# A change to a kernel

A Trainium2 kernel in raw Bass. Each change is traced through the code before it is run; then its result is given, and at the end why.

## The inputs

From the reference program:

~~~python
D_MODEL = 2048
BATCH = 1
SEQ = 256
DEPTH = 1
D_MIX = D_MODEL
NSA_HEADS = 8
NSA_KV_HEADS = 2
NSA_GROUP = NSA_HEADS // NSA_KV_HEADS
NSA_HEAD_DIM = 128
NSA_WIDTH = NSA_HEADS * NSA_HEAD_DIM
NSA_KV_WIDTH = NSA_KV_HEADS * NSA_HEAD_DIM
CMP_BLOCK = 32
CMP_STRIDE = 16
SLC_BLOCK = 64
SLC_TOP_N = 16
WINDOW = 512
SLC_QBLK = 64
WIN_QBLK = 128
RWKV_WIDTH = D_MIX - NSA_WIDTH
RWKV_HEAD_DIM = 64
RWKV_HEADS = RWKV_WIDTH // RWKV_HEAD_DIM
DECAY_LORA = 64
AAA_LORA = 64
SHIFT_COLS = 3 * RWKV_WIDTH + DECAY_LORA + AAA_LORA
NUM_BUCKETS = 32
MAX_DISTANCE = 1024
NORM_EPS = 1e-6
RWKV_GN_EPS = 64e-5
COL_Q = NSA_WIDTH
COL_KV = 6 * NSA_KV_WIDTH
COL_GATE = 3 * NSA_HEADS
COL_ZA = NSA_WIDTH
COL_ZB = RWKV_WIDTH
IN_COLS = COL_Q + COL_KV + COL_GATE + COL_ZA + SHIFT_COLS + COL_ZB
DEPTH_2 = 2
CHUNK = 64
Q_BLOCK = 128
N_MIXERS = 4
EPS = 1e-6
NEG_INF = -1e30
A_WIDTH = D_MODEL
A_HEADS = 16
A_HEAD_DIM = A_WIDTH // (2 * A_HEADS)
T5_BUCKETS = 32
T5_MAX_DIST = 128
B_HEADS = 4
def setup_inputs(seed=0):
    out = dict(first_inputs(seed))
    for name, value in second_inputs(seed + 1).items():
        if name != "x":
            out[name + "_2"] = value
    return out
def setup_inputs(seed=0):
    import zlib
    import numpy as np
    out = dict(_drawn_inputs(seed))
    spreads = {}
    factors = {'cmp_pos_k': 8.0,
     'rwkv_ln_b': 2.71,
     'a_qk_g_2': 5.78,
     'a_lambda_2': 5.82,
     'a_subln_g_2': 7.053,
     'b_gate_bias_2': 3.388,
     'b_out_g_2': 7.303}
    for name, (base, spread) in spreads.items():
        noise = np.random.default_rng([zlib.crc32(name.encode()), seed]).standard_normal(out[name].shape)
        drawn = base * np.exp(spread * noise) if base else spread * noise
        out[name] = __import__('jax').numpy.asarray(drawn.astype(out[name].dtype))
    for name, factor in factors.items():
        out[name] = (out[name] * factor).astype(out[name].dtype)
    return out
~~~

## The kernel

This version passes the check below. Parts that the changes do not touch are left out, as marked.

~~~python
import math
from contextlib import ExitStack
import numpy as np
import concourse.bass as bass
from concourse import mybir
F32 = mybir.dt.float32
F32R = mybir.dt.float32r
ACT = mybir.ActivationFunctionType
ALU = mybir.AluOpType
AX = mybir.AxisListType.X
P = 128
S = 256
NT = S // P
D = 2048
KT = D // P
PIECES = 4
HEAD, LATE = 4, 10
KP = KT // PIECES
NEG = -1e30
# ... lines 20 to 24 left out
T2_Q, T2_K, T2_G, T2_V = 0, 16, 32, 48
T3_Q, T3_K, T3_LR, T3_G, T3_V = 0, 8, 16, 32, 48
NCMP, OWN = 15, 7
CMP_BLOCK, CMP_STRIDE = 32, 16
NSA_H, DIFF_H = 8, 16
# ... lines 30 to 32 left out
K_ID, K_ONE, K_BLK, K_LOW, K_UP, K_UPI, K_LV1T, K_LV = 0, 128, 256, 384, 512, 640, 768, 896
# ... lines 34 to 50 left out
    for lv in range(5):
        b, j = 2 << lv, np.arange(LQ_W[lv])[None, :]
        col = j if lv < ODD else j // b * 2 * b + b + j % b
# ... lines 54 to 57 left out
    for tt in range(NT):
        end = np.arange(NCMP) * CMP_STRIDE + CMP_BLOCK - 1
# ... lines 60 to 62 left out
    return np.concatenate([np.asarray(c, np.float32) for c in cols], axis=1)
# ... lines 64 to 67 left out
    return np.concatenate([halves, whole], axis=1).astype(np.float32)
def half_sums(k, pe, n, rows, out, sq, first, last):
    at = K_WIN2 + 62 - 2 * n
# ... lines 71 to 85 left out
def view(ap, dims):
    return bass.AP(ap.tensor, ap.offset, [list(ap.ap[0])] + [list(d) for d in dims])
# ... lines 88 to 93 left out
def semaphores(nc, ctx, prefix, names):
    sems = [ctx.enter_context(nc.semaphore(f"{prefix}_{n}")) for n in names.split()]
    def clear():
        nums = sorted(s.num for s in sems)
        while nums:
            n = 1
            while n < len(nums) and nums[n] == nums[0] + n:
                n += 1
            nc.gpsimd.sem_clear(range(nums[0], nums[0] + n))
            nums = nums[n:]
    ctx.callback(clear)
    return sems
def sbuf(nc, ctx, name, shape, dt=F32):
    return ctx.enter_context(nc.sbuf_tensor(name, shape, dt))
RAW, RING, LEAD = 6, 4, 3
ODD = 2
CW = 256
# ... lines 111 to 124 left out
def arranged(w, plan, head=0):
    order = piece_order(plan, head)
    out = np.zeros((len(order), P, PIECE), np.float32)
    for i, (c, q) in enumerate(order):
        kind, at, width = plan[c]
        k0, nk, c0, n = part(kind, width, q)
# ... lines 131 to 134 left out
def tiles(kind, col, n):
    return [(kind if WIDE else "T", (col + CW * j,), CW) for j in range(n)]
def one_tile(kind, col):
    return [(kind if WIDE else "T", (col,), P)]
def toks(col, n):
    if LONG:
        return [("V", (col + 2 * CW * j,), 2 * CW) for j in range(n // 2)]
    return [("tok", (col + CW * j,), CW) for j in range(n)]
class Gemm:
    def __init__(self, k, weights, plan, places, final, head=0):
        self.k, self.weights, self.following, self.head = k, weights, None, head
        self.chunks = [dict(kind=kind, width=width, dst=dst, after=after)
                       for (kind, _, width), (dst, after) in zip(plan, places, strict=True)]
        self.p0, self.c0 = k.pieces, k.chunks
# ... lines 149 to 155 left out
        self.starts, at = [], 0
        for c, _ in self.order:
# ... lines 158 to 160 left out
        self.units, self.sums, self.firsts, self.out = [], [], [], []
        for n, c in enumerate(self.chunks):
# ... lines 163 to 165 left out
            done = (k.evac_a, a + 1) if by == "act" else (k.evac_d, d + 1)
# ... lines 167 to 178 left out
    def end(self, c):
        return self.starts[self.last[c] + 1] if self.last[c] + 1 < self.n else self.slots
# ... lines 181 to 184 left out
        _, nk, _, n = part(self.chunks[c]["kind"], self.chunks[c]["width"], q)
        return nk * n
    def bank(self, c, u=0):
        return self.k.ps[:, c if 2 <= c < self.head else G_BANK + (self.units[c] + u) % 2, :]
    def free(self, pe, c, u=0):
        n = self.units[c] + u - 2
        if n >= 0 and not 2 <= c < self.head:
            pe.wait_ge(*self.k.released[n])
    def load(self, e, upto):
        k = self.k
        while self.loaded < min(upto, self.n):
            i = self.loaded
            p, m = self.p0 + i, self.elements(i)
            if p >= RAW:
                e.wait_ge(k.lo_made, p - RAW + 1)
            e.dma_start(k.raw[:, p % RAW, 0:m], self.weights[i, :, 0:m]).then_inc(k.raw_in[p % RAW], 16)
            self.loaded += 1
# ... lines 202 to 212 left out
    def piece(self, pe, i):
        k, p, (c, q) = self.k, self.p0 + i, self.order[i]
        spec = self.chunks[c]
        kind, w = spec["kind"], spec["width"]
        k0, nk, _, n = part(kind, w, q)
# ... lines 218 to 224 left out
        if kind == "V":
            for tt in range(NT):
                if q == 0 and tt:
                    self.free(pe, c, tt)
                ts, os = slice(tt * P, tt * P + P), self.bank(c, tt)
# ... lines 230 to 241 left out
        for kk in range(nk if kind != "V" else 0):
# ... lines 243 to 262 left out
            else:
                o = self.bank(c)
                for tt in range(NT):
# ... lines 266 to 268 left out
                    ts = slice(tt * P, tt * P + P)
# ... lines 270 to 274 left out
    def done(self, e, c, u=None):
        k, spec = self.k, self.chunks[c]
        if u == 0 and spec["kind"] == "V":
            e.wait_ge(k.tok_half, self.firsts[c] + 1)
        elif u is not None and spec["kind"] == "W":
            e.wait_ge(k.piece_used, self.p0 + self.first[c] + 2 * u + 2)
        else:
            e.wait_ge(k.piece_used, self.p0 + self.last[c] + 1)
    def pe(self, pe, first=0, upto=None):
        for i in range(first, self.n if upto is None else upto):
            yield from self.piece(pe, i)
    def act(self, act, evac, made=0, first=0, upto=None):
        return self.side(lambda g, i: g.hi(act, i), evac, made, first, upto)
    def dve(self, dve, evac, made=0, first=0, upto=None):
# ... lines 289 to 293 left out
        kind = self.chunks[c]["kind"]
# ... lines 295 to 297 left out
        elif i in self.last:
            evac(c, int(kind == "V"))
    def side(self, split, evac, made, first, upto):
        for i in range(first, self.n if upto is None else upto):
# ... lines 302 to 311 left out
            end = self.starts[i + 1] if i + 1 < self.n else self.slots
# ... lines 313 to 319 left out
def merged(slots, stages, at, s0=0):
    n = 0
    for s, _ in enumerate(slots, s0):
# ... lines 323 to 326 left out
def advance(steps, n):
    for _ in range(n):
        next(steps)
def drained(steps):
    for _ in steps:
        pass
def scaled_evac(k, g, dve, c, u):
    spec = g.chunks[c]
# ... lines 335 to 351 left out
def token_evac(k, g, act, c, u):
    spec = g.chunks[c]
# ... lines 354 to 364 left out
def woven(slots, stages, at, s0=0):
    n = 0
    for s, _ in enumerate(slots, s0):
# ... lines 368 to 374 left out
    now = at[FINISHED] + NSA_WAIT
# ... lines 376 to 379 left out
    for _ in range(NSA_H):
# ... lines 381 to 383 left out
class SparseMixer:
# ... lines 385 to 394 left out
        self.sc = ar[:, 0:2304].rearrange("p (b r n) -> p b r n", b=3, r=2)
# ... lines 396 to 412 left out
    def loads(self, sp, g, products, last, done):
# ... lines 414 to 416 left out
        for par in range(2):
# ... lines 418 to 422 left out
        parts = skewed_parts(k, sp, self.bias, 0, NSA_H, self.bi)
# ... lines 424 to 434 left out
    def pe_stages(self, pe):
        k = self.k
        ident = k.con[:, K_ID:K_ID + P]
# ... lines 438 to 444 left out
        def turned(n):
            pe.wait_ge(self.hr, 2)
            pe.transpose(k.ps[:, 4 + n, 256:256 + 2 * NCMP], self.hidt[self.own[n], :],
                         ident[self.own[n], self.own[n]]).then_inc(self.hd, 1)
# ... lines 449 to 464 left out
        def turn(h):
            pe.wait_ge(self.nrm, 4 * h + 4)
            if h:
                pe.wait_ge(self.pte, h)
            for br in range(2):
                for b in range(3):
                    mm = pe.transpose(k.ps[:, 2 + br, b * P:(b + 1) * P],
                                      self.sc[:, h % 3, br, b * P:(b + 1) * P], ident)
            mm.then_inc(self.tpd, 1)
# ... lines 474 to 489 left out
        for tt in range(NT):
# ... lines 491 to 517 left out
        for tt in range(NT):
# ... lines 519 to 549 left out
    def act_stages(self, act):
        k, nc = self.k, self.k.nc
        def exps(h):
            act.wait_ge(self.nm2, 2 * h + 2)
            for br in range(2):
                for tt in range(NT):
                    rows = slice(P, 3 * P) if tt else slice(0, P)
# ... lines 557 to 569 left out
        for tt in range(NT):
# ... lines 571 to 626 left out
    def dve_stages(self, dve):
# ... lines 628 to 630 left out
        def before(h):
# ... lines 632 to 634 left out
            for tt in range(NT):
                rows = slice(P, 3 * P) if tt else slice(0, P)
# ... lines 637 to 640 left out
            for tt in range(NT):
                rows = slice(P, 3 * P) if tt else slice(0, P)
# ... lines 643 to 645 left out
        def after(h):
# ... lines 647 to 652 left out
            for br in range(2):
                for tt in range(NT):
                    rows = slice(P, 3 * P) if tt else slice(0, P)
# ... lines 656 to 676 left out
        for tt, n in enumerate((OWN, NCMP)):
# ... lines 678 to 702 left out
        for tt in range(NT):
# ... lines 704 to 743 left out
FINISHED = -7
# ... lines 745 to 750 left out
def first_plan():
    def rows(base, hh):
        return tiles("W", C_ZA + (8 + base + 4 * hh) * P, 2)
    out = one_tile("T", C_ZA + 32 * P)
# ... lines 755 to 769 left out
def stage_slots(g):
    end = g.end
    at = [end(0) + 14, end(0) + 17, end(0) + 22]
    for hh in range(2):
        c = R_RVK + 6 * hh
        now = max(at[-1] + 2, end(c) + 2)
        at.append(now)
        waits = (end(c + 1), 0, 0, 0, end(c + 2), end(c + 3), 0, 0, 0, end(c + 4), 0, 0, 0, end(c + 5), 0, 0, 0)
        for after, gap in zip(waits, PREPARE_GAPS[hh]):
# ... lines 779 to 784 left out
        for _ in range(4):
# ... lines 786 to 790 left out
def first_layer(k, a, g, xt, following):
    nc = k.nc
    con = k.con
    ident, one, blk = (con[:, c:c + P] for c in (K_ID, K_ONE, K_BLK))
# ... lines 795 to 799 left out
    pre, va, vb = ar[0:16, 6936:7064], ar[0:81, 7064:7192], ar[0:B_END, 7192:7320]
# ... lines 801 to 805 left out
    rows = k.proj[:, 62:64, :].rearrange("p j t -> p (j t)")
# ... lines 807 to 831 left out
    def tok(t, ch, u, par):
        at = ch * 512 + u * P + 64 * par
# ... lines 834 to 868 left out
    def bank(par, y):
        return k.ps[:, 2 * par + y, :]
    def side_bank(par):
        return k.ps[:, 4 + par, :]
    at = stage_slots(g)
    late = nsa_slots(at)
    with ExitStack() as ctx:
# ... lines 876 to 884 left out
        tr, gd, tp, hi, lo, sq, ms, rt, rs, dg, bc, tr2, vec, rb, rbc = semaphores(
# ... lines 886 to 903 left out
        def spread_out(pe, done):
            for u in range(4):
                rows = slice(32 * u, 32 * u + 32)
# ... lines 907 to 1472 left out
        with nc.Block(no_gpsimd_drain=True) as block:
            @block.sync
            def _(sp):
# ... lines 1476 to 1491 left out
                products, done = (sum(s <= at[n] for s in g.starts) + LEAD + RAW - 1 for n in (FINISHED - 4, FINISHED))
# ... lines 1493 to 1496 left out
            def _(pool):
                nc.gpsimd.memset(tn[32:33, :], NEG).then_inc(neg, 1)
                def load(dst, src, sem, n):
                    pool.dma_start(dst, src).then_inc(sem, 16)
                    n[0] += 16
# ... lines 1502 to 1548 left out
            def _(pe):
# ... lines 1550 to 1560 left out
                pe.transpose(k.ps[:, 5, 0:16], pre, ident[0:16, 0:16]).then_inc(tr, 1)
                steps = chained(g.pe(pe), following.pe(pe, 0, PIECES))
                for kt in range(KT):
# ... lines 1564 to 1573 left out
                    mm.then_inc(tp, 1)
                merged(woven(steps, pe_stages(pe), at, 2 * KP), sparse.pe_stages(pe), late, 2 * KP)
            @block.scalar
            def _(act):
                act.wait_ge(gd, 1)
                nc.scalar.activation(warm, k.va[:, 0:1], ACT.Copy)
                for kt in range(KT):
                    act.wait_ge(tp, kt + 1)
# ... lines 1582 to 1593 left out
                steps = chained(g.act(act, lambda c, u: token_evac(k, g, act, c, u), RAW),
# ... lines 1595 to 1597 left out
            def _(dve):
# ... lines 1599 to 1611 left out
                nc.vector.tensor_scalar(st[:, 1, :], st[:, 0, :], 1.0 / D, EPS, ALU.mult, ALU.add).then_inc(ms, 1)
# ... lines 1613 to 1618 left out
                def evac(c, u):
                    if c == 0:
                        dve.wait_ge(bc, 1)
                        nc.vector.tensor_copy(k.rsb[:], k.ps[:, 0, 0:S]).then_inc(rs, 1)
                        dve.wait_ge(rs, 2)
                    scaled_evac(k, g, dve, c, u)
                steps = chained(g.dve(dve, evac, RAW), following.dve(dve, None, LEAD, 0, PIECES))
                merged(woven(steps, dve_stages(dve), at), sparse.dve_stages(dve), late)
def split_high(k, act, tiles, source, done):
    n = tiles.stop - tiles.start
    k.nc.scalar.activation(k.rounded[:, tiles, :], k.proj[:, source:source + n, :], ACT.Copy).then_inc(done, 1)
def split_low(k, dve, tiles, source, made, count, done):
    n = tiles.stop - tiles.start
    dve.wait_ge(made, count)
    k.nc.vector.tensor_tensor(k.rounded[:, source:source + n, :], k.proj[:, source:source + n, :],
                              k.rounded[:, tiles, :].bitcast(F32), ALU.subtract).then_inc(done, 1)
# ... lines 1635 to 1641 stand in the diff
    return (tiles("T", 0, HEAD) + tiles("W", HEAD * CW, 16 - HEAD) + toks(2 * D, 8) + tiles("W", 3 * D, 8))
def second_places(tile_rooms, tok_rooms):
    return tile_rooms(T2_Q, 16) + tok_rooms(T2_V, 16, 8) + tile_rooms(T2_G, 8)
QUADS = 4
def second_slots(g):
    end = g.end
    at = [g.starts[LATE] + 12]
    for m in range(QUADS):
        first = max(at[-1], end(2 * m + 1) + 2)
        at += [first, first + 7]
    at.append(end(7) + 16)
# ... lines 1653 to 1655 left out
    now = end(15) + 15
# ... lines 1657 to 1659 left out
    for _ in range(QUADS):
# ... lines 1661 to 1663 left out
    for _ in range(DIFF_H + 1):
# ... lines 1665 to 1667 left out
        now = max(now, end(D_G + n) + 2)
        at.append(now)
    return at + [now + 6]
def second_layer(k, a, g1, g2, g3, yg, xtok):
    nc = k.nc
    ident = k.con[:, K_ID:K_ID + P]
    one = k.con[:, K_ONE:K_ONE + P]
    xt = k.xt
    last = len(g1.chunks) - 1
    with ExitStack() as ctx:
        ar = k.arena
        sq = ar[:, 4096:5120].rearrange("p (n t) -> p n t", n=2)
        acc = ar[:, 5120:6144].rearrange("p (n t) -> p n t", n=2)
        rsy, ms = ar[:, 9984:10240], sbuf(nc, ctx, "t1_ms", [P, S])
        mst = sbuf(nc, ctx, "t1_mst", [P, NT])
        xin, sqd, acd, ssd, msd, rtd, rsd, tm, tp, xd, hd, ld, s2, a2, b2, m2, q2, r2 = semaphores(
# ... lines 1684 to 1690 stand in the diff
        ls = sbuf(nc, ctx, "df_ls", [P, 4])
        eps = sbuf(nc, ctx, "df_eps", [P, 1])
        sc = ar[:, 8448:9984].rearrange("p (a b n) -> p a b n", a=2, b=2)
        st = sbuf(nc, ctx, "df_st", [P, 2, 3, 2, NT])
        dsq, rn = sq[:, 0], sq[:, 1]
# ... lines 1696 to 1702 left out
        (bi, bm, li, ch, sp2, rcd, l1, l2, l3, l4, sqd2, ssd2, rnd, rsd2, xn, sco, pre, nm2, exd, rc2, at1, att, tpd, pte, pvd, sqo, sso,
         epd, rto, od, sg, oo) = semaphores(
            nc, ctx, "df",
            "bi bm li ch sp2 rcd l1 l2 l3 l4 sqd ssd rnd rsd xn sco pre nm2 exd rc2 at1 att tpd pte pvd sqo sso epd rto od sg oo")
        rows = (slice(0, P), slice(P, 3 * P))
        at = second_slots(g2)
# ... lines 1709 to 1716 stand in the diff
            for u in range(4):
                mm = half_sums(k, pe, i, 32, k.ps[32 * u:32 * u + 32, f, 0:S], dsq4[:, u * S:(u + 1) * S],
                               i == 0, i == QUADS - 1)
            mm.then_inc(ssd2, 1)
        def spread(pe, m):
# ... lines 1722 to 1726 left out
            for u in range(4):
                rows = slice(32 * u, 32 * u + 32)
                mm = pe.matmul(k.ps[:, 2 + u, 0:S], chosen[rows, i * P:i * P + P], rnq[rows, :], start=True, stop=True)
            mm.then_inc(sp2, 1)
        def pe_stages(pe):
# ... lines 1732 to 1746 left out
                yield
            for i in range(DIFF_H + 1):
                h = i - 1
# ... lines 1750 to 1756 stand in the diff
                        o = k.ps[:, t, :]
                        pe.matmul(o[:, 0:P], q[:, 0:P], key[:, 0:P], start=True, stop=True)
                        mm = pe.matmul(o[:, P:3 * P], q[:, P:S], key, start=True, stop=True)
                    mm.then_inc(sco, 1)
                yield
                if i:
                    pe.wait_ge(att, 2 * h + 2)
                    for b in range(3):
                        mm = pe.transpose(k.ps[:, 2, b * P:(b + 1) * P], sc[:, h % 2, 0, b * P:(b + 1) * P], ident)
# ... lines 1766 to 1768 left out
                if i:
                    pe.wait_ge(pte, h + 1)
                    pe.wait_ge(k.evac_a, k.evacs[g2.c0 + D_V + h // V_HEADS + 1][0])
# ... lines 1772 to 1788 left out
        def act_stages(act):
# ... lines 1790 to 1792 left out
            for m in range(2 * QUADS):
                act.wait_ge(k.evac_d, k.evacs[g2.c0 + 2 * m + 2][1])
# ... lines 1795 to 1810 left out
            for i in range(DIFF_H + 1):
                h = i - 1
                yield
                if i:
                    act.wait_ge(tpd, h + 1)
                    nc.scalar.activation(pt, k.ps[:, 2, 0:3 * P], ACT.Copy).then_inc(pte, 1)
# ... lines 1817 to 1838 left out
            for n in range(8):
                act.wait_ge(k.evac_d, k.evacs[g2.c0 + D_G + n + 1][1])
# ... lines 1841 to 1849 left out
        def dve_stages(dve):
# ... lines 1851 to 1854 left out
            dve.wait_ge(li, 16)
            nc.vector.tensor_tensor(lp, lv4[:, 0:4:2, :], lv4[:, 1:4:2, :], ALU.mult).then_inc(l1, 1)
            dve.wait_ge(l1, 4)
            nc.vector.tensor_reduce(ls[:, 0:2], lp, AX, ALU.add).then_inc(l2, 1)
# ... lines 1859 to 1862 left out
            nc.vector.tensor_scalar(ls[:, 3:4], ls[:, 2:3], lam_init, None, ALU.add).then_inc(l4, 1)
            def roots(f):
# ... lines 1865 to 1867 left out
                nc.vector.tensor_scalar(rnq, k.ps[:, f, 0:S], 1.0 / 64, EPS, ALU.mult, ALU.add).then_inc(rnd, 1)
# ... lines 1869 to 1889 left out
                yield
            for i in range(DIFF_H + 1):
                h = i - 1
# ... lines 1893 to 1905 stand in the diff
                yield
                yield
                yield
                if i < DIFF_H:
                    s2_, st2 = sc[:, i % 2], st[:, i % 2]
# ... lines 1911 to 1915 left out
                    for tt in range(NT):
                        nc.vector.tensor_scalar(s2_[:, 1, rows[tt]], s2_[:, 1, rows[tt]], st2[:, 2, 1, tt:tt + 1], None,
# ... lines 1918 to 1932 left out
            for n in range(8):
                dve.wait_ge(sg, n + 1)
                dve.wait_ge(od, 2 * n + 2)
                z2 = k.proj[:, T2_G + 2 * n:T2_G + 2 * n + 2, :]
                nc.vector.tensor_tensor(z2, z2, k.proj[:, T2_Q + 2 * n:T2_Q + 2 * n + 2, :], ALU.mult).then_inc(oo, 1)
                if n:
                    split_low(k, dve, slice(2 * n - 2, 2 * n), T2_G + 2 * n - 2, k.o2_hi, n, k.o2_lo)
                yield
            split_low(k, dve, slice(14, 16), T2_G + 14, k.o2_hi, 8, k.o2_lo)
            yield
# ... lines 1943 to 1962 stand in the diff
                for c in range(last):
                    pool.wait_ge(sqd, c + 1)
                    if c == 0:
# ... lines 1966 to 1968 left out
                    nc.gpsimd.tensor_tensor(acc[:, 0], acc[:, 0], sq[:, c % 2], ALU.add).then_inc(acd, 1)
                for n in range(8):
# ... lines 1971 to 1975 left out
                    nc.gpsimd.tensor_tensor(acc[:, 1], acc[:, 1], sq[:, n % 2], ALU.add).then_inc(a2, 1)
                for u in range(4):
                    rows, at0 = slice(32 * u, 32 * u + 32), K_ID + 32 * u
                    if u:
                        pool.wait_ge(ch, u)
                    else:
# ... lines 1982 to 1992 stand in the diff
                    wide = g1.chunks[c]["kind"] == "W"
                    if wide and u == 0:
                        return
                    if wide:
                        act.wait_ge(k.tile_sum, g1.sums[c] + 2)
                        raw = yg[:, 2 * c:2 * c + 2, :].rearrange("p j t -> p (j t)")
                    else:
                        g1.done(act, c)
                        raw = g1.bank(c)
                    if c >= 2:
                        act.wait_ge(acd, c - 1)
                    nc.scalar.activation(sq[:, c % 2], raw, ACT.Square).then_inc(sqd, 1)
                    if wide:
                        act.wait_ge(sqd, c + 1)
                    for n in range(2):
                        j = 2 * c + n
                        m = nc.scalar.activation(yg[:, j, :], raw[:, n * S:(n + 1) * S], ACT.Copy,
                                                 scale=k.vb[:, B_POST + j:B_POST + j + 1])
                    m.then_inc(k.evac_a, 1)
                drained(g1.act(act, evac, PIECES + LEAD, PIECES))
                act.wait_ge(msd, 1)
                nc.scalar.activation(rsy[:], ms[:], ACT.Sqrt).then_inc(rtd, 1)
                steps = chained(g2.act(act, lambda c, u: token_evac(k, g2, act, c, u), LEAD),
# ... lines 2016 to 2023 left out
                for n in range(8):
                    act.wait_ge(xd, n + 1)
# ... lines 2026 to 2037 left out
            def _(dve):
                def evac(c, u):
                    if g1.chunks[c]["kind"] == "W":
                        g1.done(dve, c, u)
                        o = g1.bank(c, u)
                        nc.vector.tensor_reduce(yg[:, 2 * c + u, :], halves(o), AX, ALU.add).then_inc(k.tile_sum, 1)
                drained(g1.dve(dve, evac, PIECES + LEAD, PIECES))
                dve.wait_ge(ssd, 1)
                nc.vector.tensor_scalar(ms[:], k.ps[:, 5, 0:S], 1.0 / D, EPS, ALU.mult, ALU.add).then_inc(msd, 1)
# ... lines 2047 to 2049 left out
                steps = chained(g2.dve(dve, lambda c, u: scaled_evac(k, g2, dve, c, u), LEAD),
                                g3.dve(dve, None, LEAD, 0, PIECES))
                def scaled(n):
                    y2 = yg[:, 2 * n:2 * n + 2, :]
                    nc.vector.tensor_tensor(y2, y2, view(rsy[:, 0:1], [[0, 2], [1, S]]), ALU.mult).then_inc(tm, 1)
                def low(n):
                    for kt in (2 * n, 2 * n + 1):
                        dve.wait_ge(hd, kt + 1)
                        nc.vector.scalar_tensor_tensor(out=xt[:, kt, S:2 * S], in0=k.xT[:, kt, :],
# ... lines 2059 to 2071 stand in the diff
                    if n >= 2:
                        advance(steps, g2.starts[n - 1] - g2.starts[n - 2])
                advance(steps, late - g2.starts[6])
                norm_means(k, dve, b2, ms, mst, m2)
                norm_scales(k, dve, q2, r2)
                merged(steps, dve_stages(dve), at, late)
            @block.tensor
            def _(pe):
# ... lines 2080 to 2124 stand in the diff
def norm_sums(k, pe, acc, done):
    one = k.con[:, K_ONE:K_ONE + P]
    for h in range(2):
        pe.matmul(k.ps[:, 5, 0:S], one, acc[:, h * S:(h + 1) * S], start=(h == 0), stop=(h == 1))
    for tt in range(NT):
# ... lines 2130 to 2132 left out
    mm.then_inc(done, 1)
def norm_means(k, dve, summed, ms, mst, done):
    dve.wait_ge(summed, 1)
    k.nc.vector.tensor_scalar(ms[:], k.ps[:, 5, 0:S], 1.0 / D, EPS, ALU.mult, ALU.add)
    k.nc.vector.tensor_scalar(mst[:], k.ps[:, 4, 0:NT], 1.0 / D, EPS, ALU.mult, ALU.add).then_inc(done, 1)
def norm_roots(k, act, means, ms, mst, done):
    act.wait_ge(means, 1)
    k.nc.scalar.activation(k.rsb[:], ms[:], ACT.Sqrt)
    k.nc.scalar.activation(k.rst[:], mst[:], ACT.Sqrt).then_inc(done, 1)
def norm_scales(k, dve, roots, done):
    dve.wait_ge(roots, 1)
    k.nc.vector.reciprocal(k.rsb[:], k.rsb[:])
    k.nc.vector.reciprocal(k.rst[:], k.rst[:]).then_inc(done, 1)
    dve.wait_ge(done, 1)
def third_plan():
    return one_tile("T", 6160 - P) + tiles("W", 0, 8) + toks(2048, 8) + tiles("W", 4096, 8)
# ... lines 2149 to 2153 left out
def third_slots(g):
    end = g.end
    now = end(0) + 20
    at = [now]
# ... lines 2158 to 2161 left out
        now = max(now + gap, end(c) + 2)
        at.append(now)
    for h in range(GLA_H):
        now = max(now + 4, end(gla_values(h)) + 3)
# ... lines 2166 to 2168 left out
        now = max(now, end(GLA_G + n) + 2)
# ... lines 2170 to 2172 left out
def third_layer(k, a, g1, g2, g3):
# ... lines 2174 to 2177 left out
    H, DK, DV, CH = GLA_H, GLA_DK, GLA_DV, GLA_CHUNK
# ... lines 2179 to 2189 left out
    at = third_slots(g2)
    lead = g2.starts[PIECES + 1]
    with ExitStack() as ctx:
# ... lines 2193 to 2199 left out
        sc = ar[:, 8192:8192 + H * (S + P)].rearrange("p (h t) -> p h t", h=H)
        hd, ld, s2, a2, b2, m2, q2, r2, hf = semaphores(nc, ctx, "t2", "hd ld s2 a2 b2 m2 q2 r2 hf")
# ... lines 2202 to 2264 left out
        def dve_stages(dve):
# ... lines 2266 to 2321 left out
            def copies(h):
                dve.wait_ge(scd, h + 1)
                if h == 0:
                    dve.wait_ge(lz, 3)
                for rows, lo, hi in ((slice(0, 64), 0, S + P), (slice(64, P), CH, S), (slice(64, P), S + CH, S + P)):
                    nc.vector.tensor_copy(sc[rows, h, lo:hi], k.ps[rows, h % 2, lo:hi]).then_inc(sce, 1)
# ... lines 2328 to 2419 left out
        with nc.Block(no_gpsimd_drain=True) as block:
# ... lines 2421 to 2428 left out
            def _(pool):
                nc.gpsimd.memset(wg, 0.0).then_inc(wz, 1)
                for n in range(8):
# ... lines 2432 to 2436 left out
                    nc.gpsimd.tensor_tensor(acc[:], acc[:], sq[:, n % 2], ALU.add).then_inc(a2, 1)
            @block.scalar
            def _(act):
# ... lines 2440 to 2449 left out
                def evac(c, u):
                    if c and not u:
                        high(c - 1)
                        square(c - 1)
                drained(g1.act(act, evac, PIECES + LEAD, PIECES))
                high(last)
                steps = chained(g2.act(act, lambda c, u: token_evac(k, g2, act, c, u), LEAD),
# ... lines 2457 to 2463 left out
            def _(dve):
# ... lines 2465 to 2471 left out
                def evac(c, u):
                    g1.done(dve, c, u)
                    if g1.chunks[c]["kind"] == "W":
                        xj, o = k.xT[:, 2 * c + u, :], g1.bank(c, u)
                        nc.vector.tensor_tensor(xj, o[:, 0:S], xj, ALU.add).then_inc(hf, 1)
                        dve.wait_ge(hf, g1.sums[c] - g1.sums[0] + u + 1)
                        nc.vector.tensor_tensor(xj, o[:, S:2 * S], xj, ALU.add).then_inc(k.tile_sum, 1)
                    else:
                        x2 = k.xT[:, 2 * c:2 * c + 2, :]
                        nc.vector.tensor_tensor(x2, g1.bank(c).rearrange("p (j t) -> p j t", j=2), x2,
                                                ALU.add).then_inc(k.evac_d, 1)
                    if c and not u:
                        low(c - 1)
                drained(g1.dve(dve, evac, PIECES + LEAD, PIECES))
                low(last)
                steps = chained(g2.dve(dve, lambda c, u: scaled_evac(k, g2, dve, c, u), LEAD),
# ... lines 2488 to 2493 left out
            def _(pe):
# ... lines 2495 to 2497 left out
                g2.reads(ready, lambda kt: xt[:, kt, 0:S], lambda kt: xt[:, kt, S:2 * S])
# ... lines 2499 to 2503 left out
                drained(g1.pe(pe, PIECES))
                steps = chained(g2.pe(pe), g3.pe(pe, 0, PIECES))
                advance(steps, lead)
                pe.wait_ge(a2, 8)
                norm_sums(k, pe, acc, b2)
                merged(steps, pe_stages(pe), at, lead)
# ... lines 2510 to 2588 stand in the diff
    drained(toeplitz_parts(k, e, dst, h0, heads, sem))
def toeplitz_parts(k, e, dst, h0, heads, sem):
    row = k.rows_dram.shape[1] * 384
    for p0 in range(0, P, SKEW):
        at = k.rows_dram.offset + h0 * 384 + P - 1 - p0
        src = bass.AP(k.rows_dram.tensor, at, [[row - 1, SKEW], [384, heads], [1, S]])
        own = bass.AP(k.rows_dram.tensor, at + P, [[row - 1, SKEW], [384, heads], [1, P]])
        e.dma_start(dst[p0:p0 + SKEW, :, P:3 * P], src).then_inc(sem, 16)
        e.dma_start(dst[p0:p0 + SKEW, :, 0:P], own).then_inc(sem, 16)
        yield
def skewed_parts(k, e, dst, h0, heads, sem):
    row = k.rows_dram.shape[1] * 384
    for p0 in range(0, P, SKEW):
        at = k.rows_dram.offset + h0 * 384 + P - 1 - p0
        src = bass.AP(k.rows_dram.tensor, at, [[row - 1, SKEW], [384, heads], [1, S]])
        e.dma_start(dst[p0:p0 + SKEW, :, :], src).then_inc(sem, 16)
        yield
# ... lines 2606 to 2610 left out
def program(nc, a, out):
    k = Kernel()
    k.nc = nc
    k.chunks = k.pieces = k.sums = k.firsts = 0
    k.evacs, k.released = [(0, 0)], []
    with ExitStack() as ctx:
        k.raw = sbuf(nc, ctx, "w_raw", [P, RAW, PIECE])
        base = -(-nc.sbuf_base // 32) * 32
        k.proj = sbuf(nc, ctx, "proj", [P, 64, S])
        k.rounded = nc.alloc_sbuf_tensor_at("proj_rounded", [P, 64, S], F32R, offset=base)
        k.con = sbuf(nc, ctx, "con", [P, K_END])
# ... lines 2622 to 2625 left out
        k.ps = ctx.enter_context(nc.psum_tensor("ps", [P, 8, 512], F32))
        k.rows_dram = nc.dram_tensor("bias_rows_dram", [SKEW, NSA_H + DIFF_H, 384], F32, kind="Internal").ap()
        k.rows_out, k.w1_in, k.hi_made, k.lo_made, k.piece_used, k.evac_a, k.evac_d = (
            ctx.enter_context(nc.semaphore(n)) for n in
            ("rows_out", "w1_in", "hi_made", "lo_made", "piece_used", "evac_a", "evac_d"))
        k.tile_sum, k.tok_first, k.tok_half = (
            ctx.enter_context(nc.semaphore(n)) for n in ("tile_sum", "tok_first", "tok_half"))
        k.va_in, k.vb_in, k.tab_in, k.half_done = (
            ctx.enter_context(nc.semaphore(n)) for n in ("va_in", "vb_in", "tab_in", "half_done"))
        k.raw_in = [ctx.enter_context(nc.semaphore(f"raw_in{i}")) for i in range(RAW)]
        k.o1_hi, k.o1_lo, k.o1_yhi, k.o1_ylo, k.o2_hi, k.o2_lo, k.o3_hi, k.o3_lo = (
            ctx.enter_context(nc.semaphore(n)) for n in ("o1_hi", "o1_lo", "o1_yhi", "o1_ylo", "o2_hi", "o2_lo", "o3_hi", "o3_lo"))
# ... lines 2638 to 2640 left out
        k.arena = sbuf(nc, ctx, "arena", [P, 10240])
        k.xT = k.arena[:, 0:KT * S].rearrange("p (j t) -> p j t", j=KT)
        def tile_rooms(t0, n, after=None):
# ... lines 2644 to 2650 left out
        def by_kind(c):
            return "act" if c["kind"] in ("tok", "V") else "dve"
        in1 = Gemm(k, a["w_in"], first_plan(), first_places(k, tile_rooms, one_room, tok_rooms), by_kind)
        out1 = Gemm(k, a["w_out"], out_plan(), tile_rooms(T_Y, 8), lambda c: "act")
        in2 = Gemm(k, a["a_w_in_2"], second_plan(), second_places(tile_rooms, tok_rooms), by_kind, HEAD)
        out2 = Gemm(k, a["a_w_out_2"], out_plan(), tile_rooms(T_Y, 8), lambda c: None if c["kind"] == "W" else "dve")
        in3 = Gemm(k, a["b_w_in_2"], third_plan(), third_places(tile_rooms, one_room, tok_rooms), by_kind)
        out3 = Gemm(k, a["b_w_out_2"], last_plan(), [(None, None)] * len(last_plan()), lambda c: "dve")
        for g, then in zip((in1, out1, in2, out2, in3), (out1, in2, out2, in3, out3)):
            g.following = then
        first_layer(k, a, in1, k.xt, out1)
# ... lines 2662 to 2668 stand in the diff
        "b_gate_bias_2", "b_out_g_2", "b_w_out_2"]
def kernel(**inputs):
    import concourse.bacc as bacc
    from concourse.bass_utils import run_bass_kernel_spmd
    nc = bacc.Bacc("TRN2", target_bir_lowering=False, num_devices=1)
    arrays, args = {}, {}
    given = {n: inputs[n] for n in _INS}
    for name, plan, head in (("w_in", first_plan(), 0), ("w_out", out_plan(), 0), ("a_w_in_2", second_plan(), HEAD),
# ... lines 2677 to 2682 stand in the diff
    for name, value in given.items():
# ... lines 2684 to 2690 stand in the diff
~~~

## The check

Each version is built for the chip and then run in the instruction-level simulator with its race detector on. The run must end, and the outputs must be finite and agree with the reference within bounds. A version can fail by a data race, a semaphore race, a deadlock, NaN or inf, wrong values, a read of memory that it has not written, or a refusal by the build. The simulator fills memory that was never written with NaN and refuses most reads of bytes that still belong to an earlier tile.

## Change 1, to the kernel above

~~~diff
--- before.py
+++ after.py
@@ -1635,7 +1635,7 @@
 OUT1_HIGH = (slice(0, 4), slice(4, 8), slice(8, 12), slice(44, 48))
 def first_high(kt):
     return OUT1_HIGH[kt // 4].start + kt % 4
-DIFF_A = 10
+DIFF_A = 7
 D_V, V_HEADS = 16, 4 if LONG else 2
 D_G = D_V + DIFF_H // V_HEADS
 def second_plan():
@@ -1684,7 +1684,7 @@
             nc, ctx, "t1", "xin sqd acd ssd msd rtd rsd tm tp xd hd ld s2 a2 b2 m2 q2 r2")
         v = k.proj[:, T2_V:T2_V + 16, :].rearrange("p j t -> p (j t)").rearrange("p (t n) -> p t n", t=NT)
         lam_init = 0.8 - 0.6 * math.exp(0.0)
-        bias_a = k.proj[:, T2_G:T2_G + 15, :].rearrange("p j t -> p (j t)").rearrange("p (h n) -> p h n", h=DIFF_A)
+        bias_a = k.proj[:, T2_G:T2_G + DIFF_A, :]
         lv = k.proj[:, T2_G + 15, :]
         bias_b = ar[:, 6144:8448].rearrange("p (h n) -> p h n", h=DIFF_H - DIFF_A)
         gq, gs = sbuf(nc, ctx, "df_gq", [P, 2]), sbuf(nc, ctx, "df_gs", [P, 1])
@@ -1709,8 +1709,6 @@
         late = g2.starts[LATE]
         def table(h):
             return bias_a[:, h, :] if h < DIFF_A else bias_b[:, h - DIFF_A, :]
-        def turned(n):
-            return g2.bank(0) if n == 0 else k.ps[:, (0, 2, 3, 0, 1, 4, 0, 1)[n], :]
         def sums(pe, m):
             f, i = m // QUADS, m % QUADS
             pe.wait_ge(sqd2, m + 1)
@@ -1750,7 +1748,7 @@
                 if i < DIFF_H:
                     pe.wait_ge(xn, 2 * QUADS)
                     if i:
-                        pe.wait_ge(pre, i)
+                        pe.wait_ge(pre, 2 * i)
                     for t in range(2):
                         ps_ = slice(64 * t, 64 * t + 64)
                         q, key = k.proj[ps_, T2_Q + i, :], k.proj[ps_, T2_K + i, :]
@@ -1893,13 +1891,15 @@
                 if i < DIFF_H:
                     dve.wait_ge(sco, i + 1)
                     if i == 0:
-                        dve.wait_ge(bm, 4)
+                        dve.wait_ge(bm, 2)
                     if i >= 2:
                         dve.wait_ge(tpd, i - 1)
-                    nc.vector.tensor_tensor(sc[:, i % 2], k.ps[:, 0:2, 0:3 * P],
-                                            view(table(i)[:, 0:1], [[0, 2], [1, 3 * P]]), ALU.add).then_inc(pre, 1)
-                    dve.wait_ge(pre, i + 1)
                     for tt in range(NT):
+                        nc.vector.tensor_tensor(sc[:, i % 2, :, rows[tt]], k.ps[:, 0:2, rows[tt]],
+                                                view(table(i)[:, P - P * tt:P - P * tt + 1], [[0, 2], [1, P + P * tt]]),
+                                                ALU.add).then_inc(pre, 1)
+                    for tt in range(NT):
+                        dve.wait_ge(pre, 2 * i + tt + 1)
                         nc.vector.tensor_reduce(st[:, i % 2, 0, :, tt], sc[:, i % 2, :, rows[tt]], AX, ALU.max,
                                                 negate=True).then_inc(nm2, 1)
                 yield
@@ -1943,20 +1943,18 @@
         with nc.Block(no_gpsimd_drain=True) as block:
             @block.sync
             def _(sp):
-                sp.dma_start(xtok, a["x"][0].rearrange("(t p) n -> p t n", p=P)).then_inc(xin, 16)
+                sp.dma_start(k.xT[:], a["x_turned"]).then_inc(xin, 16)
+                sp.dma_start(lv[:], a["a_lambda_2"][0].rearrange("a b -> (a b)").partition_broadcast(P)).then_inc(li, 16)
+                parts_a = skewed_parts(k, sp, bias_a, NSA_H, DIFF_A, bi)
+                parts_b = skewed_parts(k, sp, bias_b, NSA_H + DIFF_A, DIFF_H - DIFF_A, bi)
+                for c in range(P // SKEW):
+                    g1.load(sp, PIECES + RAW + 2 * c + 3)
+                    next(parts_a)
+                    g1.load(sp, PIECES + RAW + 2 * c + 4)
+                    next(parts_b)
                 g1.load(sp, g1.n)
-                g2.load(sp, RAW + LEAD - 1)
-                sp.wait_ge(tp, 8)
-                sp.dma_start(lv[:], a["a_lambda_2"][0].rearrange("a b -> (a b)").partition_broadcast(P)).then_inc(li, 16)
-                parts_a = toeplitz_parts(k, sp, bias_a, NSA_H, DIFF_A, bi)
-                parts_b = toeplitz_parts(k, sp, bias_b[:], NSA_H + DIFF_A, DIFF_H - DIFF_A, bi)
-                for c in range(P // SKEW):
-                    next(parts_a)
-                    g2.load(sp, RAW + PIECES * (2 * c + 1))
-                    next(parts_b)
-                    g2.load(sp, RAW + PIECES * (2 * c + 2))
                 g2.load(sp, g2.n)
-                sp.wait_ge(bi, 2 * SKEW_DONE)
+                sp.wait_ge(bi, 16 * 2 * (P // SKEW))
                 g3.load(sp, PIECES + RAW)
             @block.gpsimd
             def _(pool):
@@ -1982,11 +1980,10 @@
                         pool.wait_ge(a2, 8)
                     nc.gpsimd.tensor_copy(chosen[rows, :].rearrange("p (a b) -> p a b", a=2 * QUADS),
                                           view(k.con[rows, at0:at0 + 1], [[1, 2 * QUADS], [0, 64]])).then_inc(ch, 1)
-                pool.wait_ge(bi, 2 * SKEW_DONE)
-                for part in (bias_a, bias_b[:]):
-                    nc.gpsimd.memset(part[0:64, :, 64:P], NEG).then_inc(bm, 1)
-                    nc.gpsimd.memset(part[0:64, :, 5 * 64:3 * P], NEG).then_inc(bm, 1)
-                pool.wait_ge(bm, 4)
+                pool.wait_ge(bi, 16 * 2 * (P // SKEW))
+                for part in (bias_a, bias_b):
+                    nc.gpsimd.memset(part[0:64, :, 3 * 64:S], NEG).then_inc(bm, 1)
+                pool.wait_ge(bm, 2)
             @block.scalar
             def _(act):
                 def evac(c, u):
@@ -2059,13 +2056,12 @@
                                                        scalar=k.vb[:, B_N0 + kt:B_N0 + kt + 1],
                                                        in1=xt[:, kt, 0:S].bitcast(F32),
                                                        op0=ALU.mult, op1=ALU.subtract).then_inc(ld, 1)
+                dve.wait_ge(xin, 16)
                 scaled(0)
                 for n in range(8):
                     dve.wait_ge(tm, n + 1)
-                    dve.wait_ge(tp, n + 1)
-                    nc.vector.tensor_tensor(k.xT[:, 2 * n:2 * n + 2, :],
-                                            turned(n).rearrange("p (j t) -> p j t", j=2),
-                                            yg[:, 2 * n:2 * n + 2, :], ALU.add).then_inc(xd, 1)
+                    x2 = k.xT[:, 2 * n:2 * n + 2, :]
+                    nc.vector.tensor_tensor(x2, x2, yg[:, 2 * n:2 * n + 2, :], ALU.add).then_inc(xd, 1)
                     if n < 7:
                         scaled(n + 1)
                     low(n)
@@ -2080,45 +2076,24 @@
                 def ready(pe, c, kt):
                     if c == 0:
                         pe.wait_ge(ld, kt + 1)
-                    elif c < HEAD and kt == 0 and c >= 2:
-                        pe.wait_ge(xd, c)
                 g2.reads(ready, lambda kt: xt[:, kt, 0:S], lambda kt: xt[:, kt, S:2 * S])
                 def ready_out(pe, c, kt):
                     if c == 0 and kt % 2 == 0:
                         pe.wait_ge(k.o2_lo, kt // 2 + 1)
                 g3.reads(ready_out, lambda kt: k.rounded[:, T2_Q + kt, :],
                          lambda kt: k.rounded[:, T2_G + kt, :])
-                def turn(n):
-                    if n == 0:
-                        pe.wait_ge(xin, 16)
-                        g2.free(pe, 0)
-                    if n >= 6:
-                        pe.wait_ge(xd, n - 2)
-                    for u in range(2):
-                        for tt in range(NT):
-                            kt = 2 * n + u
-                            mm = pe.transpose(turned(n)[:, u * S + tt * P:u * S + (tt + 1) * P],
-                                              xtok[:, tt, kt * P:(kt + 1) * P], ident)
-                    mm.then_inc(tp, 1)
                 steps = g1.pe(pe, PIECES)
                 advance(steps, g1.starts[g1.n - 1] - g1.starts[PIECES])
                 pe.wait_ge(acd, last)
                 for h in range(2):
                     pe.matmul(k.ps[:, 5, 0:S], one, acc[:, 0, h * S:(h + 1) * S], start=(h == 0), stop=False)
                 drained(steps)
-                turn(0)
                 pe.wait_ge(sqd, last + 1)
                 for h in range(2):
                     mm = pe.matmul(k.ps[:, 5, 0:S], one, sq[:, last % 2, h * S:(h + 1) * S], start=False, stop=(h == 1))
                 mm.then_inc(ssd, 1)
-                for n in range(1, 6):
-                    turn(n)
                 steps = chained(g2.pe(pe), g3.pe(pe, 0, PIECES))
-                advance(steps, g2.starts[4])
-                turn(6)
-                advance(steps, g2.starts[5] - g2.starts[4])
-                turn(7)
-                advance(steps, late - g2.starts[5])
+                advance(steps, late)
                 pe.wait_ge(a2, 8)
                 norm_sums(k, pe, acc[:, 1], b2)
                 merged(steps, pe_stages(pe), at, late)
@@ -2510,79 +2485,38 @@
 def out_plan():
     return tiles("T", 0, 1) + tiles("W", CW, 7)
 def last_plan():
-    return [("tok", (0,), CW)] + toks(CW, 6) + [("tok", (7 * CW,), CW)]
+    return tiles("T", 0, 7) + one_tile("T", 7 * CW) + one_tile("T", 7 * CW + P)
 def last_projection(k, g, out):
     nc = k.nc
-    ident = k.con[:, K_ID:K_ID + P]
-    xtok = k.arena[:, 4096:8192].rearrange("p (t n) -> p t n", t=NT)
-    parts, at = [], 0
-    for c, spec in enumerate(g.chunks):
-        if spec["kind"] == "V":
-            parts += [(c, tt, slice(tt, tt + 1), at, 2 * CW) for tt in range(NT)]
-        else:
-            parts.append((c, 0, slice(0, NT), at, CW))
-        at += spec["width"]
-    turns = (1, 3, 5) if len(g.chunks) == 8 else (1, 2, 3)
-    stage = k.arena[:, 8192:9216].rearrange("p (b n) -> p b n", b=2)
+    rooms, at = [], 0
+    for spec in g.chunks:
+        rooms.append(slice(at, at + spec["width"] // P))
+        at += spec["width"] // P
     with ExitStack() as ctx:
-        tp, tc, st0, st1 = semaphores(nc, ctx, "t3", "tp tc st0 st1")
-        stored = (st0, st1)
+        stored, = semaphores(nc, ctx, "t3", "stored")
         with nc.Block(no_gpsimd_drain=True) as block:
             @block.sync
             def _(sp):
-                for n, (c, tt, ts, col, w) in enumerate(parts):
+                for c, js in enumerate(rooms):
                     g.load(sp, g.last[c] + 3 + RAW)
-                    sp.wait_ge(*k.released[g.units[c] + tt])
-                    o = out.rearrange("(t p) n -> p t n", p=P)[:, ts, col:col + w]
-                    sp.dma_start(o, stage[:, n % 2].rearrange("p (t n) -> p t n", n=w)).then_inc(stored[n % 2], 16)
-                for par in range(2):
-                    sp.wait_ge(stored[par], 16 * len(parts[par::2]))
+                    sp.wait_ge(k.evac_d, k.evacs[g.c0 + c + 1][1])
+                    sp.dma_start(out[:, js, :], k.xT[:, js, :]).then_inc(stored, 16)
+                sp.wait_ge(stored, 16 * len(rooms))
             @block.scalar
             def _(act):
-                def copies(q):
-                    for tt in range(NT):
-                        n = 2 * q + tt
-                        act.wait_ge(tp, n + 1)
-                        nc.scalar.activation(xtok[:, tt, q * 512:(q + 1) * 512], k.ps[:, n % 6, :],
-                                             ACT.Copy).then_inc(tc, 1)
-                def evac(c, u):
-                    if c in turns and (g.chunks[c]["kind"] != "V" or u):
-                        copies(turns.index(c) + 1)
-                copies(0)
-                drained(g.act(act, evac, PIECES + LEAD, PIECES))
+                drained(g.act(act, lambda c, u: None, PIECES + LEAD, PIECES))
             @block.vector
             def _(dve):
                 def evac(c, u):
-                    n = next(i for i, x in enumerate(parts) if x[0] == c and (x[1] == u or g.chunks[c]["kind"] != "V"))
-                    _, _, ts, col, w = parts[n]
-                    g.done(dve, c, u)
-                    dve.wait_ge(tc, 2 * ((col + w - 1) // 512) + 2)
-                    if n >= 2:
-                        dve.wait_ge(stored[n % 2], 16 * (n // 2))
-                    nc.vector.tensor_tensor(stage[:, n % 2].rearrange("p (t n) -> p t n", n=w),
-                                            g.bank(c, u).rearrange("p (t n) -> p t n", n=w),
-                                            xtok[:, ts, col:col + w],
-                                            ALU.add).then_inc(k.evac_d if u or w == CW else k.tok_first, 1)
+                    x2 = k.xT[:, rooms[c], :]
+                    n = rooms[c].stop - rooms[c].start
+                    g.done(dve, c)
+                    nc.vector.tensor_tensor(x2, g.bank(c)[:, 0:n * S].rearrange("p (j t) -> p j t", j=n), x2,
+                                            ALU.add).then_inc(k.evac_d, 1)
                 drained(g.dve(dve, evac, PIECES + LEAD, PIECES))
             @block.tensor
             def _(pe):
-                def turn(q):
-                    for tt in range(NT):
-                        n = 2 * q + tt
-                        if n >= 6:
-                            pe.wait_ge(tc, n - 5)
-                        for u in range(4):
-                            mm = pe.transpose(k.ps[:, n % 6, u * P:(u + 1) * P], k.xT[:, 4 * q + u, tt * P:(tt + 1) * P],
-                                              ident)
-                        mm.then_inc(tp, 1)
-                steps = g.pe(pe, PIECES)
-                turn(0)
-                now = g.starts[PIECES]
-                for q, c in enumerate(turns, 1):
-                    advance(steps, g.end(c) - now)
-                    now = g.end(c)
-                    turn(q)
-                drained(steps)
+                drained(g.pe(pe, PIECES))
 SKEW = 16
 SKEW_DONE = 16 * 2 * (P // SKEW)
 def toeplitz(k, e, dst, h0, heads, sem):
@@ -2662,7 +2596,7 @@
         xtok = k.proj[:, T_FEAT + 8:T_FEAT + 24, :].rearrange("p j t -> p (j t)").rearrange("p (t n) -> p t n", t=NT)
         second_layer(k, a, out1, in2, out2, k.proj[:, T_Y:T_Y + 16, :], xtok)
         third_layer(k, a, out2, in3, out3)
-        last_projection(k, out3, out[0])
+        last_projection(k, out3, out)
 _INS = ["x", "pre_norm_g", "w_in", "rel_bias_table", "cmp_pos_k", "cmp_pos_v", "cmp_k_w2", "cmp_v_w2", "rwkv_mu", "rwkv_w0", "rwkv_w2", "rwkv_a0", "rwkv_a2", "rwkv_k_k",
         "rwkv_k_a", "rwkv_r_k", "rwkv_ln_w", "rwkv_ln_b", "w_out", "post_norm_g", "norm_g_2", "rel_bias_2",
         "a_w_in_2", "a_qk_g_2", "a_lambda_2", "a_subln_g_2", "a_w_out_2", "b_w_in_2", "b_w_gate_2",
@@ -2677,6 +2611,7 @@
                              ("a_w_out_2", out_plan(), 0), ("b_w_in_2", third_plan(), 0),
                              ("b_w_out_2", last_plan(), 0)):
         given[name] = arranged(np.asarray(inputs[name])[0], plan, head)
+    given["x_turned"] = np.asarray(inputs["x"])[0].T.reshape(KT, P, S).transpose(1, 0, 2)
     given["cmp_w1"] = np.stack([np.asarray(inputs[n])[0].reshape(CMP_BLOCK, P, P).transpose(1, 0, 2)
                                 for n in ("cmp_k_w1", "cmp_v_w1")], axis=1)
     given["constants"], given["buckets"], given["selectors"] = constants(), bucket_tables(), selectors()
@@ -2684,7 +2619,7 @@
         v = np.ascontiguousarray(value)
         arrays[f"in_{name}"] = v
         args[name] = nc.dram_tensor(f"in_{name}", v.shape, mybir.dt.from_np(v.dtype), kind="ExternalInput").ap()
-    out = nc.dram_tensor("out_0", (1, S, D), F32, kind="ExternalOutput").ap()
+    out = nc.dram_tensor("out_0", (P, KT, S), F32, kind="ExternalOutput").ap()
     program(nc, args, out)
     r = run_bass_kernel_spmd(nc, [arrays], core_ids=[0])
-    return r.results[0]["out_0"]
+    return np.ascontiguousarray(np.asarray(r.results[0]["out_0"]).transpose(2, 1, 0)).reshape(1, S, D)
~~~

### Trace

1. Hunks in order.
- `DIFF_A` goes from 10 to 7. `bias_a` becomes `k.proj[:, 32:39, :]`. `bias_b` stays at arena columns 6144:8448, now for 9 heads. `lv` stays at `k.proj[:, 47, :]`.
- `turned` is removed. The PE wait on `pre` becomes `2 * i`.
- The DVE bias add is split over `tt`, with `pre` at two per head and `bm` at 2.
- The sync block loads `x_turned` into `k.xT`, then `lv`, then both bias tables, all beside `g1`'s loads. The `tp >= 8` wait is gone.
- The pool memsets become one per table.
- The DVE residual add goes in place on `k.xT` after `xin`.
- The PE transposes `turn` are removed.
- `last_plan` and `last_projection` use transposed output, stored from `k.xT`.
- The host adds `x_turned` and turns the result back.

2. Bias table sizes. `bias_a` is [128, 7, 256]. `bias_b` is 8448 - 6144 = 2304 = 9 * 256. `table(6)` is `bias_a[:, 6]`, `table(7)` is `bias_b[:, 0]` and `table(15)` is `bias_b[:, 8]`, so all 16 heads are covered. `bias_b` is clear of `sq` and `acc` (4096:6144) and of `sc` (from 8448).

3. Does the 256-wide table hold the same values? `toeplitz_parts` wrote columns P:3P from `at` and columns 0:P from `at + P`. `skewed_parts` writes 0:S from `at`, so the old own block is columns P:2P. With tt=0 the view starts at P and is 128 long; with tt=1 it starts at 0 and is 256 long. These match `rows[0]` = 0:128 and `rows[1]` = 128:384. The old masks 64:P and 320:384 both become 192:256, which is `3 * 64:S`. The values agree.

4. `pre` counts. At i=0 the adds raise `pre` to 1 and 2, and the reductions wait for 1 and 2. At i=7 they reach 15 and 16 against waits of 15 and 16. At i=15 they reach 31 and 32. Before the scores of head i, PE waits for `2 * i`, which is every read of banks 0 and 1 for head i-1. The score slot's reuse still waits `tpd >= i - 1`. VectorE takes one PSUM input and one SBUF input, and the output is fp32, so the operands are legal.

5. `bi` and `bm`. `P // SKEW` is 8, with two generators and one DMA per step, so 16 DMAs give 256. Both waits are `16 * 2 * 8` = 256, the full total. `bm` gets 2 increments and both of its waits ask for 2. Each generator is stepped 8 times and yields 8 times.

6. `xT` load. The host array is (16, 128, 256) transposed to (128, 16, 256), matching `k.xT`. The named tensors of this layer start at arena column 4096, beyond `xT`'s 0:4096. DVE waits `xin >= 16` before the first in-place add, and each add n waits `tm >= n + 1`. The first layer's arena tiles belong to an earlier block. This closes.

7. The `lv` load. The old order was `g1.load(sp, g1.n)`, `g2.load(...)`, `sp.wait_ge(tp, 8)`, then the DMA into `lv`. `tp` reached 8 only after `turn(7)`, which PE issued after `drained(steps)` of `g1`. Now the second instruction of the sync block is `sp.dma_start(lv[:], ...).then_inc(li, 16)`, with no wait before it. Does anything still read proj tile 47 at that time? `lv = k.proj[:, T2_G + 15, :]` with `T2_G = 32` gives tile 47, and 4 * 64 floats fill all 256 columns of it.

8. `OUT1_HIGH = (slice(0, 4), slice(4, 8), slice(8, 12), slice(44, 48))`, and `first_high(kt)` returns `OUT1_HIGH[kt // 4].start + kt % 4`. For kt = 15 that is 44 + 3 = 47. `split_high` takes such tile slices and writes `k.rounded[:, tiles, :]`. `k.rounded` is allocated at `offset=base`, the aligned address that `k.proj` takes, with the same shape and a 4-byte dtype. So the rounded high part for contraction tile 15 of the first `w_out` product occupies the bytes of `lv`. The printed lines leave out the `reads` call of `out1`, but the table's name and the helper leave no other evident user.

9. Is that operand finished before the second layer's block? The first layer runs only `following.pe(pe, 0, PIECES)`, pieces 0 to 3 of `out1`, which is chunk 0. The second layer runs `steps = g1.pe(pe, PIECES)` from piece 4 to the end, the seven remaining chunks. Each needs all 16 contraction tiles, kt = 15 among them. The first of these chunks reads tile 47 shortly after the block starts, and the last reads it near the end of `g1`.

10. Can a semaphore order the two? SP issues `xT` and then `lv` at once. PE's remaining `g1` pieces wait on weight splits and released banks, never on `li`. SP waits on nothing that PE signals before issuing `lv`. The matmul reads of tile 47 in the first of these chunks and the DMA write are therefore unordered on every schedule. The later pieces would also multiply with lambda values in place of activations, which would spoil numbers too, but the unordered pair is met first.

11. `bias_a` at tiles 32:39 is also written during `g1`. The old version kept `xtok` in 16 tiles from `T_FEAT + 8` and loaded it at block start, so those tiles were free. `T_FEAT` is not printed, so whether 32:39 lies within them stays open, and nothing is rested on it. Arena columns 6144:8448 show no `g1` use.

12. Removed PE work. `turn(0)` took `g2.free(pe, 0)` along with it; chunk 0 now relies on `piece`, whose code for this kind is partly left out. Head banks 2 and 3 had waited on `xd` only because `turned` used them, and nothing printed in this block writes them earlier. Bank 5 is rewritten by `norm_sums` only after `a2 >= 8`, which follows the DVE read behind `msd`.

13. Last projection. Widths are 7 * 256 + 128 + 128 = 2048. The rooms are 0:2 up to 12:14, then 14:15 and 15:16. DVE waits `g.done(dve, c)`, adds the bank to `xT` and increments `evac_d`. SP waits for `k.evacs[g.c0 + c + 1][1]` before storing, and at the end waits for 16 * 9. The output (128, 16, 256) transposed (2, 1, 0) and reshaped gives (1, 256, 2048). No fault.

14. Weighing. The bias layout, counts, residual and output all hold in the printed lines. The `lv` DMA lost the `tp >= 8` wait that kept it behind `out1`'s matmuls, and it now writes tile 47 while those matmuls still read it as `first_high(15)`. The forecast is a data race between an SP DMA write and PE reads. The remaining doubt is only the left-out `reads` call of `out1`.

Verdict before the run: it fails with a data race (chance of passing: 12 in 100).

### Result

The version failed with a data race.

~~~text
RaceCondition: Single-core race (core 0)
READ(proj_rounded_49) without proper synchronization with prior op WRITE(proj) that updates df_li to 16, but this READ only waited on df_li >= 0. The prior op is SDMA packets on HWDGE queue of SP (qSPDynamicHW) engines 0,1,2,3,4,5,6,7,8,9,10,11,12,13,14,15 (#165 on engine 0).
Prior Instruction I-7540 :  SP DMACopy out=[dt.float32@proj_set+12032:[[16384, 128], [1, 256]]] in=[dt.float32@in_a_lambda_2_set:[[0, 128], [1, 256]]] queue=qSPDynamicHW mode=Copy oob_is_err=True cce_op=AluOpType.bypass single_packet=False ant_dge_precooked=True  update:S[df_li]+=16
Current Instruction I-9772 :  PE Matmult out=[dt.float32@ps_set+3584:[[4096, 128], [1, 256]]] in=[dt.float32r@proj_rounded_49_set+12032:[[16384, 128], [1, 256]], dt.float32r@w_hi_set+3840:[[4096, 128], [1, 128]]] start_tensor_calc=False stop_tensor_calc=False tile_size=(128, 128) tile_position=(0, 0) 
~~~

## Trying a fix

Steps 7 to 10 found this. I-7540 is the SP DMA into `lv`; offset 12032 is 47 * 256, tile 47, and I-9772 is PE's read of it. The repair must hold `lv` until `out1`'s last piece is used. Step 11's `bias_a`, possibly over other operands of `out1`, likely needs the same wait.

~~~diff
--- before.py
+++ after.py
@@ -1945,13 +1945,16 @@
             def _(sp):
                 sp.dma_start(k.xT[:], a["x_turned"]).then_inc(xin, 16)
-                sp.dma_start(lv[:], a["a_lambda_2"][0].rearrange("a b -> (a b)").partition_broadcast(P)).then_inc(li, 16)
                 parts_a = skewed_parts(k, sp, bias_a, NSA_H, DIFF_A, bi)
                 parts_b = skewed_parts(k, sp, bias_b, NSA_H + DIFF_A, DIFF_H - DIFF_A, bi)
                 for c in range(P // SKEW):
-                    g1.load(sp, PIECES + RAW + 2 * c + 3)
-                    next(parts_a)
                     g1.load(sp, PIECES + RAW + 2 * c + 4)
                     next(parts_b)
                 g1.load(sp, g1.n)
+                g2.load(sp, RAW + LEAD - 1)
+                sp.wait_ge(k.piece_used, g1.p0 + g1.n)
+                sp.dma_start(lv[:], a["a_lambda_2"][0].rearrange("a b -> (a b)").partition_broadcast(P)).then_inc(li, 16)
+                for c in range(P // SKEW):
+                    next(parts_a)
+                    g2.load(sp, RAW + PIECES * (c + 1))
                 g2.load(sp, g2.n)
                 sp.wait_ge(bi, 16 * 2 * (P // SKEW))
~~~

`piece_used` reaching `g1.p0 + g1.n` puts every `out1` matmul before the writes to tiles 32:39 and 47. The first eight `g2` pieces are requested before that wait, as in the passing kernel, so splits that run ahead are fed and no deadlock should arise. `bi` still totals 256. `bias_b` and `xT` still load beside `g1`. The main risk is a second fault in the arena or in the rewritten last projection that the first race hid. Chance of passing: 77 in 100.

The patched version passed the check.

The run confirms that holding `lv` behind `k.piece_used` ends the race, in the simulator only (not run on a chip). The patch cures it, and may order more than needed: the `bias_a` wait guessed at left-out lines. It gives up overlap of `lv` and `bias_a` with `g1`. "The repair must hold `lv`" is too strong: a tile that `out1` does not use would do too.

## Why change 1 failed

The rule is that two accesses to the same bytes, at least one of them a write, need an order between them, under whatever names they are made. It comes from the message, and the Trainium skill's architecture overview also calls unsynchronised access to the same memory a real hazard. Before the change, `sp.wait_ge(tp, 8)` protected `lv`: `turn(7)` came after `drained(steps)` of `g1` in PE's order. On a chip the DMA could put lambda values in place of activations that later matmuls multiply (not run).

The trace in hindsight. Steps 7 to 10 decided it, and they hold. Steps 8 and 9 rested on the left-out `reads` call of `out1`, and step 8 also on the inferred base address; the message settles both.

Step 11 left `bias_a` over tiles 32:39 open, and the patched version moves that load behind `out1` as well. `bias_b` and `k.xT` still load beside `g1` there, and the check finds no race in them. The same pass clears, for the simulator, the PSUM bank reuse of step 12, which also rested partly on left-out lines, and the output path of step 13.

To carry over. When a load is moved earlier and its wait is dropped, work out the tile range of its destination under every alias of that buffer, and compare it with every earlier read and write of those bytes that the dropped wait had put before the load. The operands that the previous product still reads were the case here.
